# A change to a kernel

A Trainium2 kernel in raw Bass. Each change is traced through the code before it is run; then its result is given, and at the end why.

## The inputs

From the reference program:

~~~python
D_MODEL = 1024
BATCH = 1
SEQ = 1024
DEPTH = 1
CHUNK = 64
N_MEM = 256
RMS_EPS = 1e-6
ATT_HEADS = 16
ATT_KV_HEADS = 2
ATT_HEAD_DIM = 64
ATT_GROUP = ATT_HEADS // ATT_KV_HEADS
ATT_DIM = ATT_HEADS * ATT_HEAD_DIM
KV_DIM = ATT_KV_HEADS * ATT_HEAD_DIM
ATT_WINDOW = 128
WIN_CHUNKS = ATT_WINDOW // CHUNK
BAND = WIN_CHUNKS * CHUNK
NEG_INF = -1e30
RWKV_HEAD = 64
RWKV_HEADS = D_MODEL // RWKV_HEAD
RWKV_DIM = RWKV_HEADS * RWKV_HEAD
LORA_W = 64
LORA_A = 64
LORA_G = 128
RWKV_SHIFT_SIZES = (RWKV_DIM, RWKV_DIM, RWKV_DIM, LORA_W, LORA_A, LORA_G)
RWKV_SHIFT_DIM = 3 * RWKV_DIM + LORA_W + LORA_A + LORA_G
GN_EPS = 64e-5
IN_SIZES = (ATT_DIM, KV_DIM, KV_DIM, RWKV_SHIFT_DIM, D_MODEL, D_MODEL)
D_IN = ATT_DIM + 2 * KV_DIM + RWKV_SHIFT_DIM + 2 * D_MODEL
X_HEADS = 4
X_HEAD_DIM = D_MODEL // X_HEADS
D_FF = 2816
kernel_name = 'hybrid_swa_sinks_rwkv7_macaron_block'
~~~

The reference program's inputs, by name, type and shape:

~~~text
x: float32 [1, 1024, 1024]
mem: float32 [1, 256, 1024]
ffn1_norm: float32 [1, 1024]
ffn1_w_gate: float32 [1, 1024, 2816]
ffn1_w_up: float32 [1, 1024, 2816]
ffn1_w_down: float32 [1, 2816, 1024]
mix_norm: float32 [1, 1024]
w_in: float32 [1, 1024, 6656]
attn_sinks: float32 [1, 16]
rwkv_mu: float32 [1, 3328]
rwkv_w0: float32 [1, 1024]
rwkv_w2: float32 [1, 64, 1024]
rwkv_a0: float32 [1, 1024]
rwkv_a2: float32 [1, 64, 1024]
rwkv_g2: float32 [1, 128, 1024]
rwkv_k_k: float32 [1, 1024]
rwkv_k_a: float32 [1, 1024]
rwkv_r_k: float32 [1, 16, 64]
rwkv_ln_w: float32 [1, 1024]
rwkv_ln_b: float32 [1, 1024]
w_out: float32 [1, 1024, 1024]
cross_norm: float32 [1, 1024]
mem_norm: float32 [1, 1024]
w_cq: float32 [1, 1024, 1024]
w_ckv: float32 [1, 1024, 2048]
w_co: float32 [1, 1024, 1024]
ffn2_norm: float32 [1, 1024]
ffn2_w_gate: float32 [1, 1024, 2816]
ffn2_w_up: float32 [1, 1024, 2816]
ffn2_w_down: float32 [1, 2816, 1024]
final_norm: float32 [1024]
~~~

## The kernel

This version passes the check below. Parts that the changes do not touch are left out, as marked.

~~~python
import concourse.bass as bass
from concourse import mybir
from contextlib import ExitStack
import numpy as np
F32 = mybir.dt.float32
F32R = mybir.dt.float32r
ACT = mybir.ActivationFunctionType
ALU = mybir.AluOpType
AX = mybir.AxisListType
ds = bass.ds
P = 128
SBUF_WORDS = 53200
D = 1024
KT = D // P
T = 1024
HALF = 512
NF = 2816 // P
CH = 64
KEEP_WORDS = 2 * (CH + T) + (T // CH) * P + 2 * T
# ... lines 20 to 49 left out
    where, at = {}, 0
# ... lines 51 to 54 left out
def build(nc, d, out, x_spill, m_spill, h_spill, a_spill, mem_spill):
    table, where = constants()
    ctx = ExitStack()
    with ctx:
        def sem(name):
            return ctx.enter_context(nc.semaphore(name))
        BASE = table.shape[1] + NPAR * KT + 2 + 16 + 2 * 16 + 8 + KT * T + KEEP_WORDS
        arena = ctx.enter_context(nc.sbuf_tensor("arena", [P, BASE], F32))
        opened = []
        work = [None]
        bank = ctx.enter_context(nc.psum_tensor("bank", [P, 8, 512], F32))
        half_parts = [ctx.enter_context(nc.sbuf_tensor(f"half_{part}", [P, KT, HALF], F32R)) for part in PARTS]
        half_panels = [ctx.enter_context(nc.sbuf_tensor(f"panels_{part}", [P, 2, KT, P], F32R)) for part in PARTS]
        FREE = SBUF_WORDS - BASE - 2 * KT * HALF - 2 * 2 * KT * P
        class Region:
            def __init__(self, at):
                self.at = at
            def __call__(self, *dims):
# ... lines 73 to 78 left out
                assert self.at <= BASE + FREE, self.at
# ... lines 80 to 92 left out
        xT = keep(KT, T)
# ... lines 94 to 96 left out
        def open_work(scope):
            work[0] = scope.enter_context(nc.sbuf_tensor(f"work{len(opened)}", [P, FREE], F32))
# ... lines 99 to 106 left out
        class Norm:
# ... lines 108 to 112 left out
            def __init__(self, src, scratch, name, width, dst=None, parts=None, bk=6, acc=None, rows=None,
# ... lines 114 to 117 left out
                self.sq = sq if rows is not None or spots is not None else [scratch(width), scratch(width)]
                self.acc = scratch(width) if acc is None else acc
# ... lines 120 to 122 left out
                Norm.splits += parts is not None
                Norm.square_sums += rows is None
# ... lines 125 to 127 left out
            def value(self, kt):
                return self.sq[kt % len(self.sq)] if self.dst is None else self.dst[:, kt]
            def square(self, act, kt):
                if self.spots is not None:
# ... lines 132 to 137 left out
            def add_square(self, dve, j):
# ... lines 139 to 141 left out
                if self.spots is not None:
# ... lines 143 to 170 left out
            def pool_low(self, pool, tiles=range(0, KT, 2)):
                if self.parts:
                    for kt in tiles:
                        self.subtract_low(pool, nc.gpsimd, kt)
            def subtract_low(self, eng, ops, kt):
                eng.wait_ge(self.high, KT * self.s0 + kt + 1)
                for (high, at, n), (low, _, _) in zip(self.pieces(0), self.pieces(1)):
                    last = ops.tensor_tensor(low[:, kt], self.value(kt)[:, at:at + n], high[:, kt].bitcast(F32),
                                             ALU.subtract)
                last.then_inc(self.low[kt % 2], 1)
# ... lines 181 to 200 left out
            def dve_average(self, dve):
                nb = self.blocks
                if self.rows is None:
# ... lines 204 to 223 left out
            def dve_scale(self, dve, tiles=range(KT)):
                for kt in tiles:
                    if self.parts and kt >= 2 and self.dst is None:
                        self.wait(dve, kt - 2)
                    self.scale_tile(dve, kt)
                    if self.parts and kt > 0 and (kt % 2 == 0 or self.dst is not None):
                        self.subtract_low(dve, nc.vector, kt - 1)
                if self.parts and tiles[-1] == KT - 1:
                    self.subtract_low(dve, nc.vector, KT - 1)
# ... lines 233 to 256 left out
        x_view = x_spill.rearrange("p (k t) -> p k t", t=T)
        s_kept_x = [sem(f"x_kept{n}") for n in range(2)]
        def ffn(done, w_gate, w_up, w_down, norm_name, nrm=None):
            scope = ExitStack()
            RING, STEPS, DOWN_RING, ACT_RING, LATE = 3, 2 * NF, 8, 10, 6
            PRE = 2 * done
            def sem(name):
                ffn_used[done].append(ffn_sems[done].enter_context(nc.semaphore(f"{name}{done}")))
                return ffn_used[done][-1]
            def two_parts(name, *dims):
                return [scope.enter_context(nc.sbuf_tensor(f"{name}_{part}{done}", [P, *dims], F32R))
                        for part in ("high", "low")]
            work[0] = scope.enter_context(nc.sbuf_tensor(f"ffn_work{done}", [P, 4 * HALF], F32))
            region = Region(BASE)
            raw = [Region(RAW0)(KT, 2, 2 * P), Region(xT_at)(KT, 2, 2 * P)]
            s_one = Region(S_ONE)(KT // 2, 2, P)
            post = [region(HALF) for _ in range(3)]
# ... lines 274 to 280 left out
            panel = [raw[0].rearrange("p a b c -> p (a b c)")[:, i * T:(i + 1) * T] for i in range(4)]
# ... lines 282 to 296 left out
            if front:
                flat_tiles = [work[0][:, i * D:(i + 1) * D] for i in range(2)] + [s_one.rearrange("p a b c -> p (a b c)")]
                tiles = [t.rearrange("p (a b) -> p a b", b=P) for t in flat_tiles]
                tiles += [raw[0][:, :, e, P:2 * P] for e in range(2)]
# ... lines 301 to 323 left out
            def block_of(g, name):
                return raw_block(raw[g % 2], name)
# ... lines 326 to 410 left out
            with nc.Block() as block:
                @block.sync
                def _(sp):
                    def load_group(g):
                        for e, src in enumerate((wg, wu)):
                            sp.dma_start(raw[g % 2][:, :, e], src[:, :, g * 2 * P:(g + 1) * 2 * P]).then_inc(
# ... lines 417 to 431 left out
                    def load_rows():
# ... lines 433 to 437 left out
                        def first_weights(i):
                            kts, fh = ((slice(0, 4), 0), (slice(4, KT), 0), (slice(0, KT), 1))[i]
                            for e, src in enumerate((wg, wu)):
                                sp.dma_start(raw[0][:, kts, e, fh * P:(fh + 1) * P],
# ... lines 442 to 468 left out
                    for e, src in enumerate((wg, wu)):
                        sp.dma_start(raw[0][:, 4:KT, e, 0:P], src[:, 0:4, 2 * P:3 * P]).then_inc(s_early, 16)
# ... lines 471 to 522 left out
                def _(pool):
                    def subtract_low(q, src):
                        pool.wait_ge(s_high, lowered(q))
                        high, low = slot(0, q), slot(1, q)
                        nc.gpsimd.tensor_tensor(low, src, high.bitcast(F32), ALU.subtract).then_inc(s_low, 1)
# ... lines 528 to 538 left out
                    for q in range(1 if front else PRE, NQ0):
                        subtract_low(q, block_of(0, FIRST_PANELS[q]))
                        if front and q == 3:
                            nrm[1].pool_root(pool)
                    for g in range(1, GROUPS):
                        for k, name in enumerate(ORDER):
                            subtract_low(panel_index(g, k), weight_of(g, name))
# ... lines 546 to 554 left out
                def _(pe):
                    mm = nc.tensor.matmul
                    def turn_tile(t):
                        pe.wait_ge(s_tile[t % 5], 16 * (t // 5 + 1))
                        for j in range(2):
                            b = TILE_BANKS[t][j]
                            before = {3: 0, 4: 1, 5: 4, 6: 2, 7: 5}.get(t)
                            if before is not None:
# ... lines 563 to 695 left out
                def _(act):
# ... lines 697 to 848 left out
                def _(dve):
# ... lines 850 to 1014 left out
            scope.close()
            return nxt
        ffn_sems, ffn_used = [ExitStack(), ExitStack()], [[], []]
        w_in = panels(d["w_in"])
        mix_norm = ffn(0, d["w_gate1"], d["w_up1"], d["w_down1"], "ffn1_norm")
        class Space:
            def __init__(self, t, at=0):
                self.t, self.at = t, at
            def __call__(self, *dims):
                n = int(np.prod(dims))
                assert self.at + n <= self.t.shape[1], (self.at, n, self.t.shape)
                v = self.t[:, self.at:self.at + n]
                self.at += n
                if len(dims) == 2:
                    v = v.rearrange("p (a b) -> p a b", a=dims[0])
                elif len(dims) == 3:
                    v = v.rearrange("p (a b c) -> p a b c", a=dims[0], b=dims[1])
                return v
        THREE = ((0, 0), (0, 1), (1, 0))
        kept = Space(arena[:, area_at:BASE])
        hA, pw = half_parts, half_panels
        kd = kept(2, CH + T)
        v_win = kept(T // CH, P)
        uT = kept(T)
        ugT = kept(T)
        kT, v_all, vT_mem = (kept.t[:, at:at + 2 * D].rearrange("p (a b) -> p a b", b=b)
                             for at, b in ((0, NMEM), (2 * (CH + T), D), (2 * (CH + T) + 2 * D, NMEM)))
        w_out, wkv = panels(d["w_out"]), panels(d["w_ckv"])
        shared_sems, shared_used = ExitStack(), []
        def shared():
            own = ExitStack()
            def sem(name):
                shared_used.append(shared_sems.enter_context(nc.semaphore(name)))
                return shared_used[-1]
            hB = [own.enter_context(nc.sbuf_tensor(f"mix_h2_{part}", [P, KT, HALF], F32R)) for part in PARTS]
            third = [own.enter_context(nc.sbuf_tensor(f"third_panel_{part}", [P, KT, P], F32R)) for part in PARTS]
            mem_parts = [own.enter_context(nc.sbuf_tensor(f"mem_{part}", [P, KT, NMEM], F32R)) for part in PARTS]
            space = Space(own.enter_context(nc.sbuf_tensor(
                "shared_work", [P, FREE - 2 * KT * HALF - 2 * KT * NMEM - 2 * KT * P], F32)))
# ... lines 1054 to 1056 left out
            nrm.sq = [space(HALF) for _ in range(2)]
            panel = [space(KT, P) for _ in range(3)]
            vT = space(CH + T)
            raw = space(2, T + 1)
            diff = space(T)
            mem_rows, mem_sq = [space(D) for _ in range(MT)], diff
            mem_sum, mem_mean, mem_root = space(MT), space(MT), space(MT)
            s_pan = [sem(f"shared_panel_loaded{j}") for j in range(3)]
# ... lines 1065 to 1085 left out
            with nc.Block() as block:
                @block.sync
                def _(sp):
                    def load(i):
                        if i >= 3:
                            sp.wait_ge(s_plow, i - 2)
                        name = ROUNDED[i]
                        if name in ("ak0", "ak1"):
                            at = COLS["ak"] + int(name[2]) * CH
                            for e in range(2):
                                sp.dma_start(panel[i % 3][:, :, e * CH:(e + 1) * CH],
                                             w_in[:, :, at:at + CH]).then_inc(s_pan[i % 3], 16)
                            return
                        at = COLS[name]
                        sp.dma_start(panel[i % 3][:], w_in[:, :, at:at + P]).then_inc(s_pan[i % 3], 16)
                    load(0)
                    for t in range(MT):
                        sp.dma_start(mem_rows[t], d["mem"][t * P:(t + 1) * P, :]).then_inc(s_mem, 16)
                    load(1)
                    load(2)
# ... lines 1106 to 1108 left out
                    load(3)
# ... lines 1110 to 1114 left out
                    load(4)
# ... lines 1116 to 1121 left out
                def _(pool):
# ... lines 1123 to 1128 left out
                    nc.gpsimd.memset(raw[:, :, 0:1], 0.0).then_inc(s_pad, 1)
# ... lines 1130 to 1137 left out
                def _(pe):
# ... lines 1139 to 1185 left out
                def _(act):
                    def round_panel(i):
                        act.wait_ge(s_pan[i % 3], LOADED[i])
# ... lines 1189 to 1200 left out
                    dst = [raw[:, 0, 1:], raw[:, 1, 1:], vT[:, CH:], kd[:, 0, CH:], kd[:, 1, CH:]]
# ... lines 1202 to 1229 left out
                def _(dve):
                    def gate_inputs():
                        dve.wait_ge(s_pad, 3)
                        for j, dst in enumerate([uT, ugT]):
                            dve.wait_ge(s_stored, 1 + j)
                            nc.vector.tensor_sub(diff[:], raw[:, j, 0:T], raw[:, j, 1:T + 1]).then_inc(s_mix, 1)
                            dve.wait_ge(s_mix, 2 * j + 1)
                            nc.vector.scalar_tensor_tensor(out=dst[:], in0=diff[:], scalar=par_u[:, j:j + 1],
                                                           in1=raw[:, j, 1:T + 1], op0=ALU.mult,
# ... lines 1239 to 1252 left out
                        nc.vector.scalar_tensor_tensor(out=mem_parts[1][:, kt], in0=mem_bank(kt),
                                                       scalar=gain("mem_norm", kt),
                                                       in1=mem_parts[0][:, kt].bitcast(F32), op0=ALU.mult,
                                                       op1=ALU.subtract).then_inc(s_mlow, 1)
                    for g in range(4):
                        dve.wait_ge(s_vt, g + 1)
                        nc.vector.tensor_copy(v_win[:, 4 * g:4 * g + 4, :].rearrange("p a b -> p (a b)"),
                                              bank[:, V_BANK[g], :]).then_inc(s_vw, 1)
                    dve.wait_ge(s_vw, 4)
            own.close()
# ... lines 1263 to 1268 stand in the diff
            a2 = Space(own.enter_context(nc.sbuf_tensor("mix_work", [P, FREE], F32)))
            ITER = 2 * PAIRS
            PROJ = ["k", "r", "v", "q", "ga", "gb"]
            NP = len(PROJ)
            UNITS = ITER * NP
            KV, OUT = UNITS, UNITS + 2 * KT
            ALL = OUT + 2
            mem_in = [hA[w][:, 0:KT // 2].rearrange("p a b -> p (a b)").rearrange("p (a b) -> p a b", b=NMEM)
                      for w in range(2)]
            def points(i):
                if i < ITER - 1:
                    return [NP * (i + 1) + j for j in range(NP - 1)]
                if i == ITER - 1:
                    return [None] + [KV + j for j in range(NP - 2)]
                if i == ITER:
                    return [KV + NP - 1 + j for j in range(NP - 1)]
                return [OUT - 2, OUT - 1]
            def inside(i):
                if i < ITER - 1:
                    return [NP * (i + 2) - 1]
                return [KV + NP - 2] if i == ITER - 1 else list(range(OUT - 6, OUT - 2))
            def stored(i, odd):
                return max(u for u in points(i) if u is not None and u % 2 == odd) + 1
            PIECES = (2, 3, 0, 1)
            DIFFS_FIRST = (ITER - 1,)
            raw = [a(KT, P) for _ in range(2)]
            prob, prob_t = a(NC, P), a(NC, P)
            base, before = ([a(NC, P) for _ in range(2)] for _ in range(2))
            assert a.at == KT * T
            scaled = a2(NC, 2, CH)
            g_out, oa, bonus = ([a2(HALF) for _ in range(2)] for _ in range(3))
            ar = [a2(NC, 3, CH) for _ in range(2)]
            zraw, zsave = a2(3, HALF + 1), a2(3, PAIRS)
            q_t, ga_t, gb_t = a2(HALF), a2(HALF), a2(HALF)
            lora = a2(2, P)
            km, rm, vm, kp = a2(HALF), a2(HALF), a2(HALF), a2(HALF)
            mixed = [km, rm, vm]
            ld, cum, pin = a2(HALF), a2(HALF), a2(HALF)
            kk, av, t1, t2, g_raw = a2(HALF), a2(HALF), a2(HALF), a2(HALF), a2(HALF)
            b_tok, k_tok, v_tok = ([a2(NC, CH) for _ in range(2)] for _ in range(3))
            state = a2(PAIRS, 2, CH)
            p1, sa = a2(CH), a2(CH)
            y_sb, yc, ysq = a2(HALF), a2(HALF), a2(HALF)
            mrg = [a2(HALF) for _ in range(2)]
            keep_row, alibi = a2(HALF), a2(P)
            mx, es, den = a2(NC), a2(NC), a2(NC)
            root_in, root, minus_half = a2(4, 2), a2(4, 2), a2(4, 2)
            half = a2(3, PAIRS)
            spread = a2(4, 2, CH)
# ... lines 1318 to 1324 left out
            x_st, z_st = by_chunk(flat(prob_t)[:, 0:HALF]), by_chunk(work[:, HALF:T])
            pend = [a2(NC) for _ in range(2)]
            n_st, n_raw = [by_chunk(work[:, 0:HALF]), by_chunk(flat(prob_t)[:, HALF:T])], by_chunk(t2)
            pex, pinv = ld, cum
            sems = {}
            def S(name):
                if name not in sems:
                    sems[name] = mix_sems.enter_context(nc.semaphore(name))
                return sems[name]
# ... lines 1334 to 1363 left out
            with nc.Block() as block:
                @block.sync
                def _(sp):
                    def load(unit):
                        if unit >= ALL:
                            return
                        if unit >= 4:
                            sp.wait_ge(S("panel_low"), unit - 3)
                        if unit < KV:
                            src = w_in[:, :, col(unit):col(unit) + P]
                        elif unit < OUT:
                            src = wkv[:, :, (unit - KV) * P:(unit - KV + 1) * P]
                        else:
                            src = w_out[:, :, (unit - OUT) * P:(unit - OUT + 1) * P]
                        sp.dma_start(raw[unit % 2][:], src).then_inc(s_raw[unit % 2], 16)
                    def load_piece(q):
                        if q < 2:
                            sp.wait_ge(S("xt_added"), 2 * len(LEVELS) * ITER)
                        else:
                            sp.wait_ge(S("piece_low"), q - 1)
                        for j in range(2):
                            sp.wait_ge(s_mw[j], 16 * (PAIRS // 2))
                        k = 2 * PIECES[q]
# ... lines 1387 to 1392 stand in the diff
                            sp.wait_ge(S("lora_ready"), 2 * i)
                        sp.dma_start(lora[0:CH, 0, :], d["w2"][:, at:at + P]).then_inc(s_lora, 16)
                        sp.dma_start(lora[CH:P, 0, :], d["a2"][:, at:at + P]).then_inc(s_lora, 16)
                        sp.dma_start(lora[:, 1, :], d["g2"][:, at:at + P]).then_inc(s_lora, 16)
                    def write_merged(b):
                        sp.wait_ge(S("merged_ready"), b + 1)
                        at = b % PAIRS * T + b // PAIRS * HALF
                        sp.dma_start(m_spill[:, at:at + HALF], mrg[b % 2][:]).then_inc(s_mw[b % 2], 16)
                    def load_second_half():
                        sp.wait_ge(S("proj_ready"), NP * PAIRS)
# ... lines 1403 to 1409 left out
                            sp.dma_start(mem_in[w].rearrange("p a b -> p (a b)").bitcast(F32), mem_spill[w]).then_inc(
                                s_memin, 16)
                    load(2)
                    load(3)
                    load_lora(0)
                    for used in shared_used:
                        sp.sem_clear(used)
                    for unit in range(4, NP + 2):
                        load(unit)
                    for i in range(ITER + 2):
# ... lines 1420 to 1425 stand in the diff
                            load_piece(3)
                        if i + 1 < ITER:
                            load_lora(i + 1)
                        for j in range(3, NP + 2):
                            load(NP * (i + 1) + j)
                        if i == PAIRS - 2:
                            load_second_half()
                        if i == ITER - 2:
                            load_mem()
                        if i > 1:
                            write_merged(i - 2)
                @block.gpsimd
                def _(pool):
                    G = nc.gpsimd
                    def subtract_panel(unit):
                        pool.wait_ge(S("panel_high"), unit - 1)
                        pool.wait_ge(S("panel_low"), unit - 2)
# ... lines 1443 to 1449 stand in the diff
                        if live:
                            pool.wait_ge(S("proj_stored"), NP * i + 3)
                            if i < PAIRS:
                                G.tensor_copy(zsave[:, :, p:p + 1], zraw[:, :, HALF:HALF + 1]).then_inc(
                                    S("edge_copied"), 1)
                            else:
                                G.tensor_copy(zraw[:, :, 0:1], zsave[:, :, p:p + 1]).then_inc(S("edge_copied"), 1)
                            pool.wait_ge(S("edge_copied"), i + 1)
                            if i > 0:
                                pool.wait_ge(S("rk_ready"), i)
                                pool.wait_ge(S("bonus_used"), i)
                                pool.wait_ge(S("v_tok_ready"), i)
                            for j in range(3):
                                G.tensor_tensor(mixed[j][:], zraw[:, j, 0:HALF], zraw[:, j, 1:1 + HALF],
# ... lines 1464 to 1514 left out
                    for i in range(ITER + 2):
# ... lines 1516 to 1518 left out
                        if i == ITER - 1:
                            subtract_panel(KV + 5)
# ... lines 1521 to 1524 left out
                def _(pe):
# ... lines 1526 to 1530 left out
                    def project(unit, first=0, end=TERMS):
# ... lines 1532 to 1535 left out
                        for term in range(first, end):
# ... lines 1537 to 1539 left out
                            if unit == KV and term == 0:
                                pe.wait_ge(s_memin, 32)
                            dst, src = bank[:, unit % 2, :], hA[hp][:, kt]
                            if unit >= KV:
# ... lines 1544 to 1561 left out
                    def prepare(i):
# ... lines 1563 to 1565 left out
                        units = points(i)
                        def point(j):
                            if j < len(units) and units[j] is not None:
# ... lines 1569 to 1573 left out
                        if live:
                            pe.wait_ge(S("proj_stored"), NP * i + 4)
                            for n in range(NC):
                                at = (window + n) * CH
                                last = heads(two(F2)[:, n, :], q_t[:, n * CH:(n + 1) * CH], kd[:, g, at:at + P])
                            last.then_inc(S("att_scores_ready"), 1)
# ... lines 1580 to 1631 left out
                        if live:
                            seen("prob_t_stored")
                            seen("rk_ready")
# ... lines 1635 to 1643 left out
                    def solve(i):
# ... lines 1645 to 1670 left out
                        def score_slot(s):
                            every = range(NC)
                            if s == 0:
                                seen("rows_ready", 4, 4)
                                seen("oa_ready")
# ... lines 1676 to 1695 left out
                            elif s == 6:
                                seen("n_stored")
                                seen("n_copied")
                                by_heads(F0, lambda n: vm[:, n * CH:(n + 1) * CH], lambda n: c("stack_ident"),
# ... lines 1700 to 1806 left out
                def _(act):
                    A = nc.scalar.activation
                    def round_panel(unit):
                        act.wait_ge(s_raw[unit % 2], 16 * (unit // 2))
                        act.wait_ge(S("proj_ready"), unit - 1)
                        A(pw[0][:, unit % 2], raw[unit % 2], ACT.Copy).then_inc(S("panel_high"), 1)
# ... lines 1813 to 1817 left out
                    def store(unit):
# ... lines 1819 to 1821 left out
                        if unit >= KV:
                            m = unit - KV
                            ins = A(kT[:, m] if m < KT else vT_mem[:, m - KT], src[:, 0:NMEM], ACT.Copy)
                        elif j < 3:
                            if i > 0:
                                act.wait_ge(S("mixed"), 3 * i)
                            ins = A(zraw[:, j, 1:1 + HALF], src, ACT.Copy)
                        elif j == 3:
                            if i > 0:
                                act.wait_ge(S("att_scores_ready"), i)
                            ins = A(q_t[:], src, ACT.Copy)
                        else:
                            if i > 0:
                                act.wait_ge(S("oa_ready") if j == 4 else S("g_gated"), i)
                            ins = A((ga_t, gb_t)[j - 4][:], src, ACT.Tanh, scale=0.5)
                        ins.then_inc(S("proj_stored"), 1)
                    def prepare(i):
# ... lines 1839 to 1844 left out
                        def next_unit(j):
                            if j < len(points(i)) and points(i)[j] is not None:
                                store(points(i)[j])
                                round_panel(points(i)[j] + 2)
# ... lines 1849 to 1851 left out
                        if live:
# ... lines 1853 to 1859 left out
                            seen("mixed", 3, 1)
                            A(t1[:], km[:], ACT.Square, scale=par_of("k_k", p)).then_inc(S("kk_squared"), 1)
                            A(kk[:], km[:], ACT.Copy, scale=par_of("k_k", p)).then_inc(S("kk_unscaled"), 1)
# ... lines 1863 to 1946 left out
                def _(dve):
# ... lines 1948 to 1955 left out
                    def prepare(i):
# ... lines 1957 to 1963 left out
                        def mix(j, mu):
                            seen("diff_ready", 3, j + 1)
                            V.scalar_tensor_tensor(out=mixed[j][:], in0=mixed[j][:], scalar=par_of(mu, p),
                                                   in1=zraw[:, j, 1:1 + HALF], op0=ALU.mult,
                                                   op1=ALU.add).then_inc(S("mixed"), 1)
# ... lines 1969 to 1980 left out
                        if live:
                            made = mark(V.tensor_scalar(alibi[:], c("dist"), c("neg_slope")[:, p:p + 1], None, ALU.mult))
                            seen("att_scores_ready")
# ... lines 1984 to 2015 left out
                            seen("mixed", 3, 3)
                            kp_made = mark(V.scalar_tensor_tensor(out=kp[:], in0=t2[:], scalar=1.0, in1=km[:],
# ... lines 2018 to 2020 left out
                            else:
                                lower_panel(KV + 2)
# ... lines 2023 to 2025 left out
                            V.tensor_tensor(k_ch, by_chunk(kp), by_chunk(pinv), ALU.mult).then_inc(
                                S("rows_ready"), 1)
                            if i < ITER - 1:
                                spread_kk()
                            V.tensor_tensor(cur[:, :, 1, :], by_chunk(rm), by_chunk(pin), ALU.mult).then_inc(
                                S("rows_ready"), 1)
                            V.scalar_tensor_tensor(out=t1[:], in0=rm[:], scalar=par_of("r_k", p), in1=kp[:],
                                                   op0=ALU.mult, op1=ALU.mult).then_inc(S("rk_ready"), 1)
# ... lines 2034 to 2037 left out
                            kk_made = mark(V.tensor_tensor(kk[:], bank[:, F1, :], kk[:], ALU.mult))
                            after(kk_made)
                            made = mark(V.scalar_tensor_tensor(out=t2[:], in0=av[:], scalar=1.0, in1=kk[:],
                                                               op0=ALU.add, op1=ALU.mult))
                            seen("exclusive_ready")
                            V.scalar_tensor_tensor(out=cur[:, :, 0, :], in0=by_chunk(kk), scalar=-1.0,
                                                   in1=by_chunk(pex), op0=ALU.mult, op1=ALU.mult).then_inc(
                                                       S("rows_ready"), 1)
                            after(made)
                            V.scalar_tensor_tensor(out=b_ch, in0=by_chunk(t2), scalar=0.5, in1=by_chunk(pinv),
# ... lines 2048 to 2061 stand in the diff
                        if out:
                            pb = b2 % PAIRS
                            seen_out("var_scale_ready")
                            seen_out("yc_stored")
                            made = mark(V.tensor_tensor(yc[:], bank[:, Y, :], yc[:], ALU.mult))
                            after(made)
                            seen_out("bonus_ready_ln")
                            made = mark(V.scalar_tensor_tensor(out=yc[:], in0=yc[:], scalar=par_of("ln_w", pb),
                                                               in1=bonus[b2 % 2][:], op0=ALU.mult, op1=ALU.add))
                            after(made)
                            made = mark(V.tensor_mul(yc[:], yc[:], g_out[b2 % 2][:]))
# ... lines 2073 to 2076 left out
                        if live:
                            seen("att_out_ready")
                            if out:
                                seen_out("merged_ready")
                            V.scalar_tensor_tensor(out=oa[i % 2][:], in0=ga_t[:], scalar=1.0, in1=bank[:, F0, :],
                                                   op0=ALU.add, op1=ALU.mult).then_inc(S("oa_ready"), 1)
                            dve.wait_ge(S("proj_stored"), NP * i + 6)
                            seen("g_stored")
                            V.scalar_tensor_tensor(out=g_out[i % 2][:], in0=gb_t[:], scalar=1.0, in1=g_raw[:],
                                                   op0=ALU.add, op1=ALU.mult).then_inc(S("g_gated"), 1)
# ... lines 2087 to 2092 stand in the diff
                        dve.wait_ge(S("panel_high"), unit - 1)
                        dve.wait_ge(S("panel_low"), unit - 2)
                        V.tensor_tensor(pw[1][:, unit % 2], raw[unit % 2], pw[0][:, unit % 2].bitcast(F32),
                                        ALU.subtract).then_inc(S("panel_low"), 1)
                    def lower_piece(q):
                        dve.wait_ge(S("piece_high"), q + 1)
                        dve.wait_ge(S("piece_low"), q)
                        k = 2 * PIECES[q]
                        V.tensor_tensor(hA[1][:, k:k + 2], staged[q % 2], hA[0][:, k:k + 2].bitcast(F32),
                                        ALU.subtract).then_inc(S("piece_low"), 1)
# ... lines 2103 to 2163 left out
                    V.tensor_copy(by_chunk(keep_row), over_chunks(c("keep"))).then_inc(s_zero, 1)
                    dve.wait_ge(s_zero, 4)
                    dve.wait_ge(S("halves_ready"), 3)
                    for i in range(ITER + 2):
                        prepare(i)
                        if i <= ITER:
                            solve(i)
                    dve.wait_ge(S("piece_low"), 4)
            own.close()
            return list(sems.values()), s_mw
        mixer_sems, s_mw = mixer()
        def cross():
            scope = ExitStack()
            own_words = FREE - 2 * KT * HALF
            work[0] = scope.enter_context(nc.sbuf_tensor("cross_work", [P, own_words], F32))
            hB = [scope.enter_context(nc.sbuf_tensor(f"cross_h2_{part}", [P, KT, HALF], F32R)) for part in PARTS]
            src = [[hA[w], hB[w]] for w in range(2)]
            r = Region(BASE)
            oT = r(KT, T)
            raw = [r(KT, P) for _ in range(2)]
            vh, mx, den = r(MT, NMEM), r(8), r(8)
            rn = Region(r.at)
            prob, prob_t = r(8, NMEM), r(MT, T)
            assert r.at <= BASE + own_words
            qh = vT_mem.rearrange("p a b -> p (a b)").rearrange("p (a b) -> p a b", b=T)
            nx = [Norm(xT[:, :, n * HALF:(n + 1) * HALF], rn, "cross_norm", HALF, parts=[[src[0][n]], [src[1][n]]], bk=7)
                  for n in range(2)]
# ... lines 2191 to 2197 stand in the diff
            Q, CO, HEADS_READY = 2 * KT, 2 * KT + 2 * XH, 2 * KT + 2 * XH
            def flat(t):
                return t.rearrange("p a b -> p (a b)")
            def half(t, kt, n):
                return t[:, kt, n * HALF:(n + 1) * HALF]
            def panel_view(k):
                if k < Q:
                    return w_out[:, :, k % KT * P:(k % KT + 1) * P]
                if k < CO:
                    return wq[:, :, (k - Q) * P:(k - Q + 1) * P]
                o = k - CO if k < CO + KT else k - CO - KT + 2
                return w_co[:, :, o * P:(o + 1) * P]
            def load(sp, k):
                if k >= 4:
                    sp.wait_ge(s_wlow, k - 3)
                sp.dma_start(raw[k % 2][:], panel_view(k)).then_inc(s_pan[k % 2], 16)
            def round_high(act, slot, k, pair):
                act.wait_ge(s_pan[slot], pair * 16)
                act.wait_ge(s_ready, k - 1)
                nc.scalar.activation(pw[0][:, slot], raw[slot][:], ACT.Copy).then_inc(s_whigh, 1)
            def subtract_low(eng, slot, k, ops=nc.gpsimd):
                eng.wait_ge(s_whigh, k - 1)
                ops.tensor_tensor(pw[1][:, slot], raw[slot][:], pw[0][:, slot].bitcast(F32),
                                        ALU.subtract).then_inc(s_wlow, 1)
# ... lines 2222 to 2236 left out
            UNITS = [(0, 0), (0, 1), (1, 0), (1, 1)] + [(o, n) for n in range(2) for o in range(2, KT)]
# ... lines 2238 to 2249 left out
                dve.wait_ge(s_ready, k)
                nc.vector.tensor_tensor(half(xT, o, n), bank[:, bk, :], half(xT, o, n), ALU.add).then_inc(s_padd, 1)
            with nc.Block() as block:
                @block.sync
                def _(sp):
                    x_view = x_spill.rearrange("p (k t) -> p k t", t=T)
                    m_view = m_spill.rearrange("p (k t) -> p k t", t=T)
                    def load_x(n, j):
                        sp.dma_start(xT[:, 4 * j:4 * j + 4, n * HALF:(n + 1) * HALF],
                                     x_view[:, 4 * j:4 * j + 4, n * HALF:(n + 1) * HALF]).then_inc(s_x[2 * n + j], 16)
# ... lines 2260 to 2268 stand in the diff
                    load_merged(0)
                    for used in mixer_sems:
                        sp.sem_clear(used)
                    load(sp, 4)
                    load_merged(1)
                    load(sp, 5)
                    load_x(1, 0)
                    load(sp, 6)
                    load_x(1, 1)
                    for k in range(7, Q + 2):
                        load(sp, k)
                    with sp.Fori(1, XH) as i:
                        for t in range(2):
                            sp.wait_ge(s_wlow, i * 2 + (Q + t - 3))
                            sp.dma_start(raw[t][:], wq[:, :, t * P:][:, :, ds(i * NMEM, P)]).then_inc(s_pan[t], 16)
                    for k in range(CO, CO + 4):
                        load(sp, k)
# ... lines 2286 to 2288 left out
                    for k in range(CO + 4, CO + KT + 4):
                        load(sp, k)
# ... lines 2291 to 2297 left out
                    for k in range(CO + KT + 4, FFN_PANEL):
                        load(sp, k)
# ... lines 2300 to 2302 left out
                def _(pe):
# ... lines 2304 to 2438 left out
                def _(pool):
# ... lines 2440 to 2442 left out
                    for k in range(2, Q + 2):
                        if k == KT + 2:
                            nx[0].pool_root(pool)
                        if 4 <= k < KT + 2:
                            for _ in range(2 if k < 6 else 1):
# ... lines 2448 to 2453 left out
                    with pool.Fori(1, XH + 1) as i:
                        for t in range(2):
                            subtract_low(pool, t, i * 2 + (Q + t))
# ... lines 2457 to 2461 left out
                def _(act):
# ... lines 2463 to 2494 left out
                    for k in range(2, Q + 2):
# ... lines 2496 to 2498 left out
                        if 4 <= k < KT + 2:
                            for _ in range(2 if k < 6 else 1):
# ... lines 2501 to 2541 left out
                def _(dve):
# ... lines 2543 to 2555 left out
                        link(V.tensor_reduce(den[:], prob[:], AX.X, ALU.add))
                        link(V.reciprocal(den[:], den[:]))
                        V.tensor_tensor(prob[:], prob[:], den[:].unsqueeze(2).broadcast_to([P, 8, NMEM]),
                                        ALU.mult).then_inc(s_norm, 1)
                    def store_out(i, first_bank):
                        for t in range(2):
                            dve.wait_ge(s_o, i * 2 + (t + 1))
                            b = first_bank + 2 * t
                            V.tensor_scalar(flat(oT[:, ds(i * 2 + t, 1), :]), flat(bank[:, b:b + 2, :]),
                                            1.0, None, ALU.mult).then_inc(s_os, 1)
# ... lines 2566 to 2575 stand in the diff
                            nx[0].add_square(dve, KT - 1)
                        elif k == KT:
                            nx[0].dve_spread(dve)
                        elif KT + 1 <= k < KT + 5:
                            nx[0].dve_scale(dve, range(2 * (k - KT - 1), 2 * (k - KT)))
                    nx[1].add_square(dve, KT - 1)
                    nx[1].dve_spread(dve)
                    nx[1].dve_scale(dve)
                    with dve.Fori(0, LAST) as i:
                        softmax(i)
# ... lines 2586 to 2588 left out
                    for u in range(CLOSE):
# ... lines 2590 to 2593 left out
                        if k < FFN_PANEL:
                            subtract_low(dve, k % 2, k, V)
# ... lines 2596 to 2607 left out
                                nf[1].add_square(dve, i)
                        if KT < u <= KT + 4:
                            dve.wait_ge(s_kept_x[0], 32)
                            nf[0].dve_scale(dve, range(2 * (u - KT - 1), 2 * (u - KT)))
                        if u > KT:
                            nf[1].add_square(dve, u - KT + 2)
                    dve.wait_ge(s_padd, Q + 2 * KT)
                    nf[0].wait(dve, KT - 2)
                    nf[0].wait(dve, KT - 1)
            scope.close()
            return nf
        shared_sems.close()
        nf = cross()
        mix_sems.close()
        ffn(1, d["w_gate2"], d["w_up2"], d["w_down2"], "ffn2_norm", nf)
        ffn_sems[1].close()
def kernel(**inputs):
    import concourse.bacc as _bacc
    from concourse.bass_utils import run_bass_kernel_spmd as _run
    def col(v):
        return np.ascontiguousarray(np.reshape(v, (-1, P)).T)
    g = {k: np.asarray(v) for k, v in inputs.items()}
    mu = g["rwkv_mu"][0]
    vec = {"ffn1_norm": g["ffn1_norm"][0], "mix_norm": g["mix_norm"][0], "cross_norm": g["cross_norm"][0],
           "mem_norm": g["mem_norm"][0], "ffn2_norm": g["ffn2_norm"][0], "final_norm": g["final_norm"],
           "mu_r": mu[0:D], "mu_k": mu[D:2 * D], "mu_v": mu[2 * D:3 * D], "w0": g["rwkv_w0"][0],
# ... lines 2634 to 2636 left out
    arrays = {
# ... lines 2638 to 2641 left out
        "w_in": g["w_in"][0], "w2": g["rwkv_w2"][0], "a2": g["rwkv_a2"][0], "g2": g["rwkv_g2"][0],
        "w_out": g["w_out"][0], "w_cq": g["w_cq"][0], "w_ckv": g["w_ckv"][0], "w_co": g["w_co"][0],
# ... lines 2644 to 2649 left out
    out = nc.dram_tensor("out", (T, D), F32, kind="ExternalOutput").ap()
    x_spill = nc.dram_tensor("x_spill", (P, KT * T), F32, kind="Internal").ap()
    m_spill = nc.dram_tensor("m_spill", (P, KT * T), F32, kind="Internal").ap()
# ... lines 2653 to 2657 left out
    return r.results[0]["out"].reshape(1, T, D)
~~~

## The check

Each version is built for the chip and then run in the instruction-level simulator with its race detector on. The run must end, and the outputs must be finite and agree with the reference within bounds. A version can fail by a data race, a semaphore race, a deadlock, NaN or inf, wrong values, a read of memory that it has not written, or a refusal by the build. The simulator fills memory that was never written with NaN and refuses most reads of bytes that still belong to an earlier tile.

## Change 1, to the kernel above

~~~diff
--- before.py
+++ after.py
@@ -1263,6 +1263,7 @@
         shared()
         ffn_sems[0].close()
         mix_sems = ExitStack()
+        s_cross_panel = [sem(f"cross_panel_loaded{j}") for j in range(2)]
         def mixer():
             own = ExitStack()
             a = Space(xT.rearrange("p a b -> p (a b)"))
@@ -1387,6 +1388,10 @@
                         sp.dma_start(staged[q % 2],
                                      m_spill.rearrange("p (k t) -> p k t", t=T)[:, k:k + 2, 0:HALF]).then_inc(
                                          s_piece[q % 2], 16)
+                    def load_out(o):
+                        at = KT * T + (o - 2) * KT * P
+                        sp.dma_start(a2.t[:, at:at + KT * P].rearrange("p (a b) -> p a b", a=KT),
+                                     w_out[:, :, o * P:(o + 1) * P]).then_inc(s_cross_panel[o % 2], 16)
                     def load_lora(i):
                         at = i % PAIRS * P
                         if i > 0:
@@ -1420,6 +1425,12 @@
                         if i == ITER:
                             load_piece(0)
                             load_piece(1)
+                            sp.wait_ge(S("att_scores_ready"), ITER)
+                            sp.wait_ge(S("oa_ready"), ITER)
+                            sp.wait_ge(S("g_gated"), ITER)
+                            sp.wait_ge(S("mixed"), 3 * ITER)
+                            load_out(2)
+                            load_out(3)
                         load(NP * (i + 1) + 2)
                         if i > ITER:
                             load_piece(2)
@@ -1443,7 +1454,7 @@
                         G.tensor_tensor(pw[1][:, unit % 2], raw[unit % 2], pw[0][:, unit % 2].bitcast(F32),
                                         ALU.subtract).then_inc(S("panel_low"), 1)
                     def next_panel(i, j):
-                        if i != ITER - 1 and j < len(points(i)) and points(i)[j] is not None:
+                        if i not in (ITER - 1, ITER) and j < len(points(i)) and points(i)[j] is not None:
                             subtract_panel(points(i)[j] + 2)
                     def prepare(i):
                         p, live, out = i % PAIRS, i < ITER, i > 1
@@ -2048,14 +2059,21 @@
                                                    op0=ALU.mult, op1=ALU.mult).then_inc(S("rows_ready"), 1)
                         if i == ITER - 1:
                             lower_panel(KV + 3)
+                        if i == ITER:
+                            lower_panel(KV + 7)
+                            lower_panel(KV + 8)
                         if out:
                             if not live:
                                 store_var()
+                            if i == ITER:
+                                lower_panel(KV + 9)
                             seen_out("var_rooted")
                             V.tensor_copy(spread, root[:].unsqueeze(3).broadcast_to([P, 4, 2, CH])).then_inc(
                                 S("var_spread"), 1)
                         if i == ITER - 1:
                             lower_panel(KV + 4)
+                        if i == ITER:
+                            lower_panel(KV + 10)
                         if i > ITER:
                             lower_piece(2)
                             lower_panel(OUT + 1)
@@ -2087,6 +2105,8 @@
                             seen("bonus_ready")
                             V.tensor_tensor(bonus[i % 2][:], bank[:, F2, :], vm[:], ALU.mult).then_inc(
                                 S("bonus_used"), 1)
+                        if i == ITER:
+                            lower_panel(KV + 11)
                         if i > ITER:
                             lower_piece(3)
                     def lower_panel(unit):
@@ -2191,7 +2211,7 @@
             s_vtr, s_vst = sem("mem_v_transposed"), sem("mem_v_stored")
             s_merged = [sem(f"merged_reloaded{j}") for j in range(2)]
             s_x = [sem(f"x_reloaded{j}") for j in range(4)]
-            s_pan = [sem(f"cross_panel_loaded{j}") for j in range(2)]
+            s_pan = s_cross_panel
             s_whigh, s_wlow, s_ready = sem("cross_panel_high"), sem("cross_panel_low"), sem("panel_products_ready")
             s_shigh, s_slow, s_padd = sem("source_high"), sem("source_low"), sem("project_added")
             w_co, wq = panels(d["w_co"]), panels(d["w_cq"])
@@ -2260,9 +2280,7 @@
                     def load_merged(j):
                         sp.dma_start(oT[:, 4 * j:4 * j + 4, HALF:T],
                                      m_view[:, 4 * j:4 * j + 4, HALF:T]).then_inc(s_merged[j], 16)
-                    load(sp, 2)
                     load_x(0, 0)
-                    load(sp, 3)
                     load_x(0, 1)
                     for j in range(2):
                         sp.wait_ge(s_mw[j], 16 * PAIRS)
@@ -2566,10 +2584,13 @@
                     dve.sem_inc(s_os, 2)
                     for k in range(Q):
                         n, o = divmod(k, KT)
+                        if k == 0:
+                            subtract_low(dve, k % 2, k + 2, V)
                         if o % 4 == 0:
                             dve.wait_ge(s_x[2 * n + o // 4], 16)
                         add_out(dve, n, o, k % 4, k + 1)
-                        subtract_low(dve, k % 2, k + 2, V)
+                        if k > 0:
+                            subtract_low(dve, k % 2, k + 2, V)
                         if 2 <= o:
                             nx[n].add_square(dve, o - 1)
                         if k == KT - 1:
~~~

### Trace

1. The diff, hunk by hunk.
 - New `s_cross_panel`, two semaphores, allocated before `mixer()`.
 - New `load_out(o)`: a DMA of a `w_out` panel into `a2.t` at word 8192 + (o-2)*1024, which increments `s_cross_panel[o % 2]`.
 - SP at `i == ITER`: four waits, then `load_out(2)` and `load_out(3)`, ahead of `load(NP*(i+1)+2)`.
 - Pool `next_panel`: nothing at `ITER`.
 - DVE `prepare(ITER)`: `lower_panel` of KV+7 to KV+11 at four places.
 - `cross()`: `s_pan = s_cross_panel`; `load(sp, 2)` and `load(sp, 3)` removed.
 - DVE in `cross()`: for k = 0, `subtract_low` comes before the `s_x` wait and `add_out`.

2. Constants: PAIRS = 8, ITER = 16, NP = 6, KV = 96, OUT = 112, ALL = 114, NC = 8.

3. Does the early panel land where `cross()` reads it? There, `oT = r(KT, T)` takes words 0 to 8192 of `cross_work`, then `raw[0]` is 8192 to 9216 and `raw[1]` is 9216 to 10240. `load_out(2)` writes 8192 to 9216 and `load_out(3)` writes 9216 to 10240. `mix_work` is [P, FREE], the whole free remainder. `cross_work` is the first tensor entered in its scope after `own.close()`, so both start at the same place. The removed loads took `panel_view(2)` and `panel_view(3)`, which are `w_out[:, :, k*P:(k+1)*P]`: same source, same [P, 8, 128] shape, both F32. The slots agree.

4. What lives in words 8192 to 10240 during the mixer? Adding the `a2` calls: `scaled` 0-1024, `g_out` to 2048, `oa` to 3072, `bonus` to 4096, `ar` (2 × 1536) to 7168, `zraw` (3 × 513) to 8707, `zsave` (24) to 8731, `q_t` to 9243, `ga_t` to 9755, `gb_t` to 10267. The DMAs therefore overwrite the end of `zraw[1]`, all of `zraw[2]`, `zsave`, `q_t`, `ga_t` and most of `gb_t`.

5. Is each last reader awaited?
 - `q_t`: the PE `heads(...)` reads end in `att_scores_ready`, one per live iteration, 16 in all. SP waits for 16. The Trainium skill's TensorE page states that matmuls complete in program order, so the increment on the last covers them.
 - `ga_t`: read by the DVE op that increments `oa_ready`; wait 16.
 - `gb_t`: read by the op that increments `g_gated`; wait 16.
 - `zraw`: read by Pool's difference and by `mix`, whose DVE op increments `mixed` after `seen("diff_ready", 3, j + 1)`; wait 48.
 - `zsave`: last read by Pool's copy into `zraw`, followed by `pool.wait_ge(S("edge_copied"), i + 1)`, the differences and `mixed`.

 ACT writes precede these readers. Later stores have unit >= KV and go to `kT` or `vT_mem`. Lines 1318 to 1324, which could hold an alias of these words, are left out; the printed `work` views are not placed by printed lines. No printed access remains open.

6. Can the new SP waits hang? All four counts are produced in `prepare(15)`. `load_piece(0)` just before already waits for `xt_added` at its full ITER count, which belongs to iteration 15's solve. What SP postpones is `load(104)`, KV+8. Before it, the loads reached NP*16+7 = 103. Iteration 15 uses `points(15)` = None, 96 to 99, rounding up to 101, and `inside(15)` = 100, rounding 102. None needs 104. No cycle.

7. Are panels KV+7 to KV+11 each lowered exactly once? `points(16)` is 101 to 105; plus 2 gives 103 to 107, which is KV+7 to KV+11. DVE lowers exactly those five. The calls of `next_panel` are left out, but its new test makes every one at 16 empty. `inside(16)` = 106 to 109 concerns KV+12 to KV+15, outside `next_panel`.

8. Order and semaphore hand-over. `lower_panel(u)` waits `panel_high >= u-1` and `panel_low >= u-2`; with panels 0 and 1 made elsewhere, the latter means that all through u-1 are lowered. Pool's KV+6 must be complete before DVE's KV+7, and Pool's next waits `panel_low` 106 before KV+12, so two engines' increments never compete for one value. Reuse of `pw[1]` is covered: `round_panel(u)` waits `proj_ready` u-1, so PE has finished unit u-2. Raw slot: `load(105)` waits `panel_low` 102, reached by DVE's KV+7; `load(109)` waits 106, reached by KV+11, whose own load 107 waits only 104 (KV+9). No SP cycle.

9. Can DVE block on a rounding that depends on a later DVE op? KV+7 and KV+8 are rounded after `next_unit(0)` and `next_unit(1)`, KV+9 after (2), KV+10 after (3), KV+11 after (4).
 - KV+9 stands before `seen_out("var_rooted")`. At i = 15 the already working `lower_panel(KV + 3)`, also index 2, stands before that same wait, and out is true there; so index 2 does not need `var_spread`.
 - KV+10 stands after the spread, exactly where KV+4, index 3, does.
 - KV+8 stands before `store_var()`. At i = 15 index 1 is KV+2, lowered still earlier, but the live placement of `store_var` is left out. A cycle would need ACT or PE to wait for the stored variance before index 1. The printed lines show no such wait, yet the ACT and PE point positions are left out.
 - KV+11 comes after the output arithmetic. SP's `write_merged(14)` comes after `load(109)`, which needs KV+11. The `mrg[0]` slot for b = 14 was last written out as b = 12, issued by SP at i = 14, so DVE does not need the later store first.

10. Legality of the moved subtracts: fp32 tensors in SBUF with equal start partitions, the same form as KV+3. The Trainium skill's VectorE page warns of inputs that start in different quadrants; both start at partition 0.

11. `cross()` semaphore counts. The removed loads gave 16 to each of `s_pan[0]` and `s_pan[1]`; `load_out` gives the same 16 each. The mixer's clear list is `list(sems.values())`, which does not hold `s_cross_panel`, so the counts survive. They are allocated after `ffn_sems[0].close()`, as the `mix_sems` semaphores are. If a DMA is still in flight across the block end, `round_high` waits the full 16, which the Trainium skill's DMA page gives as the only sign of landed data. `load(sp, 4)` into `raw[0]` waits `s_wlow >= 1`, after panel 2 was rounded and lowered, so no two DMAs share a semaphore slot unordered.

12. DVE at k = 0: `subtract_low(.., 2)` waits `s_whigh >= 1`; ACT's `round_high` for panel 2 waits `s_pan[0] >= 16` and `s_ready >= 1`. PE's first product is the same event that `add_out(.., 1)` waits for, so the subtract needs no residual addition. `s_x` is now waited before `add_out` as before, and x reaches `xT` independently. For k = 1 the order is unchanged. SP reaches `load(sp, 4)` after `load_x(0, *)`, which wait on nothing here. No cycle.

13. Weighing. The riskiest new access is the early DMA over `zraw`, `q_t`, `ga_t` and `gb_t`, closed by the four waits for 16, 16, 16 and 48. The remaining risk is a cycle at KV+8 ahead of `store_var()`, and an unseen alias; neither follows from a printed line. The forecast is that the version passes.

Verdict before the run: it passes the check (chance of passing: 84 in 100).

### Result

The version read memory that it had not written, or went out of bounds.

~~~text
RuntimeError: Attempt to read data for sbuf tensor cross_work (id: 24) accessed memory that's potentially conflicting with
  - mix_work (line 1270, 
~~~

## Trying a fix

The message, cut after "line 1270,", refuses a read through `cross_work` of bytes that still belong to `mix_work`. Change 1's `load_out` writes both panels through `a2.t`, which is `mix_work`. Then `own.close()` runs, and `cross()` reads `raw` at words 8192 to 10240 of `cross_work`. The removed `load(sp, 2)` and `load(sp, 3)` had written these bytes through `cross_work` itself. Equal addresses do not carry ownership. The repair must supply one tensor open across both phases, without more space: `mix_work` takes all of FREE. Four dead HALF buffers make exactly 2048 words: `q_t`, `ga_t`, `gb_t`, and `g_raw`, whose printed reader is the operation that raises `g_gated`, already awaited. `zraw` with 1539 words would not pack exactly. Both slots come through `load_out`; no other printed transfer has this slip.

~~~diff
--- before.py
+++ after.py
@@ -1264,9 +1264,11 @@
         ffn_sems[0].close()
         mix_sems = ExitStack()
+        carried_scope = ExitStack()
+        carried = carried_scope.enter_context(nc.sbuf_tensor("carried_panels", [P, 4 * HALF], F32))
         s_cross_panel = [sem(f"cross_panel_loaded{j}") for j in range(2)]
         def mixer():
             own = ExitStack()
             a = Space(xT.rearrange("p a b -> p (a b)"))
-            a2 = Space(own.enter_context(nc.sbuf_tensor("mix_work", [P, FREE], F32)))
+            a2 = Space(own.enter_context(nc.sbuf_tensor("mix_work", [P, FREE - 4 * HALF], F32)))
             ITER = 2 * PAIRS
             PROJ = ["k", "r", "v", "q", "ga", "gb"]
@@ -1301,10 +1303,10 @@
             ar = [a2(NC, 3, CH) for _ in range(2)]
             zraw, zsave = a2(3, HALF + 1), a2(3, PAIRS)
-            q_t, ga_t, gb_t = a2(HALF), a2(HALF), a2(HALF)
+            q_t, ga_t, gb_t, g_raw = [carried[:, n * HALF:(n + 1) * HALF] for n in range(4)]
             lora = a2(2, P)
             km, rm, vm, kp = a2(HALF), a2(HALF), a2(HALF), a2(HALF)
             mixed = [km, rm, vm]
             ld, cum, pin = a2(HALF), a2(HALF), a2(HALF)
-            kk, av, t1, t2, g_raw = a2(HALF), a2(HALF), a2(HALF), a2(HALF), a2(HALF)
+            kk, av, t1, t2 = a2(HALF), a2(HALF), a2(HALF), a2(HALF)
             b_tok, k_tok, v_tok = ([a2(NC, CH) for _ in range(2)] for _ in range(3))
             state = a2(PAIRS, 2, CH)
@@ -1390,6 +1392,6 @@
                                          s_piece[q % 2], 16)
                     def load_out(o):
-                        at = KT * T + (o - 2) * KT * P
-                        sp.dma_start(a2.t[:, at:at + KT * P].rearrange("p (a b) -> p a b", a=KT),
+                        at = (o - 2) * KT * P
+                        sp.dma_start(carried[:, at:at + KT * P].rearrange("p (a b) -> p a b", a=KT),
                                      w_out[:, :, o * P:(o + 1) * P]).then_inc(s_cross_panel[o % 2], 16)
                     def load_lora(i):
@@ -2195,5 +2197,5 @@
         def cross():
             scope = ExitStack()
-            own_words = FREE - 2 * KT * HALF
+            own_words = FREE - 2 * KT * HALF - 4 * HALF
             work[0] = scope.enter_context(nc.sbuf_tensor("cross_work", [P, own_words], F32))
             hB = [scope.enter_context(nc.sbuf_tensor(f"cross_h2_{part}", [P, KT, HALF], F32R)) for part in PARTS]
@@ -2201,5 +2203,6 @@
             r = Region(BASE)
             oT = r(KT, T)
-            raw = [r(KT, P) for _ in range(2)]
+            raw_space = Space(carried)
+            raw = [raw_space(KT, P) for _ in range(2)]
             vh, mx, den = r(MT, NMEM), r(8), r(8)
             rn = Region(r.at)
@@ -2640,4 +2643,5 @@
         shared_sems.close()
         nf = cross()
+        carried_scope.close()
         mix_sems.close()
         ffn(1, d["w_gate2"], d["w_up2"], d["w_down2"], "ffn2_norm", nf)
~~~

Both early panels are now written and read through `carried`, which stays open until `cross()` ends, so ownership no longer changes. Each phase gives up 2048 words of work tensor and places 2048 fewer words in it, so the totals hold. The new risks are a left-out alias or later reader of `g_raw`, and a left-out fixed offset into either work tensor. A race or cycle hidden by the first failure could also show. The exact space balance makes a pass likely. Chance of passing: 80 in 100.

The patched version passed the check.

The run confirms that one tensor open across both phases cures the ownership fault; the patched version was not run on a chip. The early loads and the moved subtracts stay, and the space totals hold. The wait on `mixed` stays too, though the panels no longer overwrite `zraw` or `zsave`: it is order inherited from the change. That `g_raw` has no later reader or alias in left-out lines, and that no left-out line holds a fixed offset into either work tensor that the patch breaks, rests on this run.

## Why change 1 failed

The deciding rule is the checker's: most reads of bytes that still belong to an earlier tensor are refused. It comes from the stated check, not from a skill page. Before the change, panels 2 and 3 were loaded inside `cross()` under the name by which they were then read, so neither had to survive a close.

On a chip the printed code gives the right bytes at the same offset, and `round_high` waits for the full 16 that the Trainium skill's DMA page requires. Only the checker objects there, though this is not run.

The trace in hindsight. Step 3 went wrong. It compared offsets, source and shape and ended with "The slots agree", assuming that equal addresses make the write count for the later tensor. Asking who writes `raw[0]` inside `cross()` before panel 2 is read, once the two loads were removed, would have found no one: `load(sp, 4)` comes only after that read.

Step 11 repeated the gap: it followed the semaphore counts across the boundary but not the tensor. Step 13 then ranked the overwriting of `zraw`, `q_t`, `ga_t` and `gb_t` as the riskiest access, when the read on the far side was. The recounted offsets, panel units and wait values of steps 4 to 8 hold. The KV+8 cycle left as a residual risk in step 9 is absent: the failing run already got past the mixer's block, and the patched version, with the same placement of `lower_panel(KV + 8)`, ran to its end.

To carry over. When a prefetch is moved ahead of a scope's close, check that the tensor written and the tensor read are the same live allocation, because in this check matching addresses and a satisfied semaphore do not carry the data into a new tensor.
